# A change to a kernel

A Trainium2 kernel in raw Bass. Each change is traced through the code before it is run; then its result is given, and at the end why.

## The inputs

From the reference program:

~~~python
D_MODEL = 1024
BATCH = 1
SEQ = 256
DEPTH = 2
D_MIX = D_MODEL
C_CONV = D_MIX // 4
NSA_HEADS = 4
HEAD_DIM = 64
C_NSA = NSA_HEADS * HEAD_DIM
C_SGU = D_MIX // 4
C_POOL = D_MIX // 4
CONV_K = 31
CMP_LEN = 32
CMP_STRIDE = 16
SEL_LEN = 64
SEL_TOPK = 16
WINDOW = 512
Q_BLOCK = 128
SGU_CHUNK = 128
SGU_GROUPS = 4
POOL_WINDOWS = (2, 4, 8, 16)
FFN_DIM = 2816
FFN_CONV_K = 3
ROPE_THETA = 10000.0
RMS_EPS = 1e-6
LN_EPS = 1e-5
NEG_INF = -1e30
FORCE_SCORE = 1e6
N_IN = 2 * C_CONV + C_NSA + 6 * HEAD_DIM + 3 * NSA_HEADS + 2 * C_SGU + C_POOL
DEPTH_2 = 1
GRID_W = 64
CTX_LEN = 256
MIX_WIDTH = D_MODEL
FOURIER_HEAD_DIM = 64
FOURIER_WIDTH = MIX_WIDTH // 4
FOURIER_HEADS = FOURIER_WIDTH // FOURIER_HEAD_DIM
SSD_WIDTH = MIX_WIDTH - FOURIER_WIDTH
SSD_HEAD_DIM = 64
SSD_HEADS = SSD_WIDTH // SSD_HEAD_DIM
SSD_GROUPS = 4
SSD_STATE = 128
GROUP_STATE = SSD_GROUPS * SSD_STATE
CONV_WIDTH = 3
CHUNK = 128
D_FF = 2816
N_MOD = 9
MACARON_WEIGHT = 0.5
EPS = 1e-6
def setup_inputs(seed=0):
    out = dict(first_inputs(seed))
    for name, value in second_inputs(seed + 1).items():
        if name != "x":
            out[name + "_2"] = value
    return out
def setup_inputs(seed=0):
    import zlib
    import numpy as np
    out = dict(_drawn_inputs(seed))
    spreads = {}
    factors = {'conv_ln_b': 5.433,
     'nsa_pe_k': 8.0,
     'sgu_ln_g': 3.207,
     'sgu_ln_b': 7.948,
     'ctx_2': 41.056,
     'ada_b_2': 3.747,
     'ffn1_norm_pre_2': 3.212,
     'ffn1_norm_post_2': 3.855,
     'conv_b_2': 8.0,
     'd_skip_2': 184.833,
     'ffn2_norm_pre_2': 3.46,
     'ffn2_norm_post_2': 4.361,
     'nsa_pe_v': 2.799,
     'c_ctx_2': 5.181,
     'ssd_norm_2': 2.809}
    for name, (base, spread) in spreads.items():
        noise = np.random.default_rng([zlib.crc32(name.encode()), seed]).standard_normal(out[name].shape)
        drawn = base * np.exp(spread * noise) if base else spread * noise
        out[name] = jnp.asarray(drawn.astype(out[name].dtype))
    for name, factor in factors.items():
        out[name] = (out[name] * factor).astype(out[name].dtype)
    return out
~~~

## The kernel

This version passes the check below. Parts that the changes do not touch are left out, as marked.

~~~python
from contextlib import ExitStack
import numpy as np
import concourse.bass as bass
from concourse import mybir
from concourse.alu_op_type import AluOpType as ALU
ACT = mybir.ActivationFunctionType
F32 = mybir.dt.float32
F32R = mybir.dt.float32r
AX_X = mybir.AxisListType.X
P = 128
T = 256
D = 1024
# ... lines 13 to 20 left out
N_CMP = 15
# ... lines 22 to 45 left out
def tables():
# ... lines 47 to 49 left out
    cols["ident"] = np.eye(P)
    cols["ones"] = np.ones((P, P))
    row, col = i[:, None], i[None, :]
    cols["col_ge"] = col >= row
# ... lines 54 to 115 left out
        return at, np.ascontiguousarray(np.concatenate(parts, axis=1))
    return packed(shared), packed(cols), packed(cols2)
class Event:
    def __init__(self, sem, per=1):
        self.sem, self.per = sem, per
    def after(self, call, steps=None):
        return call * self.per + (self.per if steps is None else steps)
# ... lines 123 to 139 left out
        self.eng, self.sem, self.base, self.n = eng, sem, 0, 0
# ... lines 141 to 151 left out
def build(nc, names, ins, out, at, at1, at2):
    a = dict(zip(names, ins))
    ctx = ExitStack()
    with ctx:
        def sb(name, shape, dt=F32):
            return ctx.enter_context(nc.sbuf_tensor(name, shape, dt))
        def sem(name):
            return ctx.enter_context(nc.semaphore(name))
# ... lines 160 to 162 left out
        K = {k: tab[:, o:o + w] for k, (o, w) in at.items()}
# ... lines 164 to 177 left out
        before = nc.sbuf_bytes_remaining
        with ExitStack() as one_ctx:
            def one_(name, shape, dt=F32):
                return one_ctx.enter_context(nc.sbuf_tensor(name, shape, dt))
            vrow = one_("vrow", [R_ROWS, P])
            perow = one_("perow", [32, P])
            pecol = one_("pecol", [P, 32])
            frow = one_("frow", [88, 2, P])
            sgln = one_("sgln", [P, 2, T])
            wsp = one_("wsp", [P, 4, P])
            bsp = one_("bsp", [P, 2, P])
            cw1 = one_("cw1", [P, 32, 64])
            cw2 = one_("cw2", [P, 192])
            pw = one_("pw", [P, 2, P])
            glu = one_("glu", [P, 2, PAD + T])
            zpad = one_("zpad", [P, 2, 16 + T])
            psum2 = one_("psum2", [P, 4, 16 + T])
            gates = one_("gates", [P, 2, 12])
            hid = one_("hid", [P, 16])
            kc = one_("kc", [P, 16])
# ... lines 198 to 203 stand in the diff
            srt = one_("srt", [P, 4])
            tab1 = one_("tab1", [P, a["tables_1"].shape[1]])
            K.update({k: tab1[:, o:o + w] for k, (o, w) in at1.items()})
            size_one = before - nc.sbuf_bytes_remaining
        tab2 = sb("tab2", [P, a["tables_2"].shape[1]])
        K2 = {k: tab2[:, o:o + w] for k, (o, w) in at2.items()}
        cT = sb("cT", [P, KD, T])
        h0 = cT[:].rearrange("p k t -> p (k t)")[:, 0:GROUPS * 2 * GW].rearrange("p (g d c) -> p g d c", g=GROUPS, d=2)
# ... lines 212 to 222 left out
        with ExitStack() as turn_ctx:
            def tmp(name, shape, dt=F32):
                return turn_ctx.enter_context(nc.sbuf_tensor(name, shape, dt))
            wspT = tmp("wspT", [P, 4, P])
            aT = tmp("aT", [P, 2, T])
            sig = tmp("sig", [P, 2, T])
# ... lines 229 to 237 left out
            cbuf = tmp("cbuf", [P, 32, N_CMP])
# ... lines 239 to 241 left out
            probc = tmp("probc", [P, 8, 16])
# ... lines 243 to 248 left out
            convy = aT
        with ExitStack() as turn_ctx:
            def tmp(name, shape, dt=F32):
                return turn_ctx.enter_context(nc.sbuf_tensor(name, shape, dt))
# ... lines 253 to 256 left out
        with ExitStack() as turn_ctx:
            def tmp(name, shape, dt=F32):
                return turn_ctx.enter_context(nc.sbuf_tensor(name, shape, dt))
# ... lines 260 to 279 left out
        lin = ctx.enter_context(nc.psum_tensor("lin", [P, RING, 512], F32))
        acc = ctx.enter_context(nc.psum_tensor("acc", [P, 4, 512], F32))
        misc = ctx.enter_context(nc.psum_tensor("misc", [P, 512], F32))
# ... lines 283 to 364 left out
        m_vx = event("gate_values_turned", 2)
        m_bn = event("gate_variance_ready", 1)
        m_br = event("gate_root_ready", 1)
        m_vn = event("gate_values_centred", 1)
        m_vw = event("gate_values_ready", 1)
        m_ws = event("spatial_weights_ready", 1)
# ... lines 371 to 373 left out
        m_cy = event("conv_ready", 1)
        m_cs = event("conv_sum_ready", 2)
        m_cc = event("conv_centred", 1)
        m_cq = event("conv_squares", 1)
# ... lines 378 to 384 left out
        def mm(out_, lhsT, rhs, start=True, stop=True, **kw):
            return nc.tensor.matmul(out_, lhsT, rhs, start=start, stop=stop, **kw)
        def mm3(out_, w, xh, xl, first, last):
            wh, wl = w
            mm(out_, wh, xh, start=first, stop=False, skip_group_check=True)
            mm(out_, wh, xl, start=False, stop=False, skip_group_check=True)
            return mm(out_, wl, xh, start=False, stop=last, skip_group_check=True)
# ... lines 392 to 461 left out
        def load_gate_weights(eng, layer):
            for j, name in enumerate(("sgu_ln_g", "sgu_ln_b")):
                eng.dma_start(sgln[:, j, :], a[name][bass.ds(layer, 1), :].broadcast_to([P, T])).then_inc(s_parw, 16)
            eng.dma_start(wsp[:], one(a["sgu_w"], layer).rearrange("g t s -> t g s")).then_inc(s_parw, 16)
            for g in range(4):
                eng.dma_start(bsp[64 * (g % 2):64 * (g % 2) + 64, g // 2, :],
                             one(a["sgu_b"], layer)[g:g + 1, :].broadcast_to([64, P])).then_inc(s_parw, 16)
# ... lines 469 to 491 left out
        def root_act(act, c):
            act.wait_ge(e_ss.sem, e_ss.after(c))
            nc.scalar.activation(root[:], misc[:, 0:T], ACT.Sqrt, bias=K["eps6"], scale=1.0 / D).then_inc(e_rt.sem, 1)
# ... lines 495 to 502 left out
        def pre_act(act, c, x, x_ready, shift=None, between=None):
            for k in range(KD):
                x_ready(act, k)
                nc.scalar.activation(work[:, k, :], x[:, k, :], ACT.Square).then_inc(e_sq.sem, 1)
# ... lines 507 to 516 left out
        def pre_dve(dve, st, c, x, gain, shift=None):
# ... lines 518 to 537 left out
        def post_act(act, c, used):
            for b in range(4):
# ... lines 540 to 543 left out
                nc.scalar.activation(work[:, 2 * b:2 * b + 2, :], acc[:, b, :].rearrange("p (k t) -> p k t", k=2),
                                     ACT.Square).then_inc(e_psq.sem, 1)
            root_act(act, POST(c))
        def post_dve(dve, st, c, gain, x):
            rstd_dve(dve, st, POST(c))
            def add(k):
                dve.tensor_tensor(x[:, k, :], x[:, k, :], work[:, k, :], ALU.add).then_inc(e_xo.sem, 1)
# ... lines 551 to 558 left out
        def post_pool(pool, c, x):
            for k in range(0, KD, 2):
                pool.wait_ge(e_pt.sem, e_pt.after(c, k // 2 + 1))
                pool.tensor_tensor(x[:, k, :], x[:, k, :], work[:, k, :], ALU.add).then_inc(e_xe.sem, 1)
# ... lines 563 to 598 left out
        def ffn_pe(pe, f, n0, post, more=lambda down, j, turn: None, before_sums=lambda: None):
            def up(j, turn):
# ... lines 601 to 607 left out
                for s in range(2):
                    for k in range(KD):
                        if static and j == 0 and s == 0:
                            pe.wait_ge(e_h.sem, e_h.after(PRE_OF(f), k + 1))
                        i = mm3(lin[:, n.slot, s * T:(s + 1) * T], [t[:, s, k, :] for t in w], hhi[:, k, :],
# ... lines 613 to 628 left out
        def ffn1_act(act, f, n0, width=lambda k: CHUNK):
# ... lines 630 to 635 left out
            def step(j, turn):
                i = turn * RING + j
                static = isinstance(turn, int)
                if not (static and turn == 0 and j < 2):
                    high(i - 2, (j - 2) % RING)
                if not (static and turn == 0 and j < 1):
                    gelu(i - 1, (j - 1) % RING)
                split_high(act, n0.at(j + 2, turn))
                act.wait_ge(s_used, n0.count(j + 1) + turn * RING)
                if not (static and turn == 0):
                    act.wait_ge(e_al.sem, f * FB + i - 2)
                slot = n0.at(j).slot
                for s in range(2):
                    b = i + s * FB
                    nc.scalar.activation(taps[:, j, s, :], lin[:, slot, s * T:(s + 1) * T], ACT.Identity,
                                         bias=fcol[:, 1, bass.ds(b + 44, 1)], scale=fcol[:, 1, bass.ds(b, 1)])\
                        .then_inc(e_c0.sem, 1) if s else \
                        nc.scalar.activation(taps[:, j, s, :], lin[:, slot, s * T:(s + 1) * T], ACT.Identity,
                                             bias=fcol[:, 1, bass.ds(b + 44, 1)], scale=fcol[:, 1, bass.ds(b, 1)])
            by_threes(act, UP_CHUNKS, step)
# ... lines 656 to 658 left out
        def ffn1_dve(dve, st, f, n0):
            def step(j, turn):
                i = turn * RING + j
                split_low(dve, n0.at(j + 2, turn))
                dve.wait_ge(e_c0.sem, f * FB + i + 1)
                slot = n0.at(j).slot
                for tap in (1, 0):
                    d = 2 - tap
                    for s in range(2):
                        ins = dve.scalar_tensor_tensor(
                            out=taps[:, j, s, d:T], in0=lin[:, slot, s * T:(s + 1) * T - d],
                            scalar=fcol[:, 0, bass.ds(i + (s * FB + 44 * tap), 1)], in1=taps[:, j, s, d:T],
                            op0=ALU.mult, op1=ALU.add)
                    if tap:
                        st(ins)
                    else:
                        ins.then_inc(e_cv.sem, 1)
            by_threes(dve, UP_CHUNKS, step, st, RING)
        def ffn1_pool(pool, f, n0):
# ... lines 678 to 680 left out
            def low(i, slot):
                pool.wait_ge(e_ah.sem, f * FB + i + 1)
                pool.tensor_tensor(alo[:, bass.ds(i, 1), :].squeeze(1), prod[:, slot, :],
                                   ahi[:, bass.ds(i, 1), :].squeeze(1).bitcast(F32), ALU.subtract).then_inc(e_al.sem, 1)
            def step(j, turn):
                i = turn * RING + j
                split_low(pool, n0.at(j + 2, turn))
                if not (isinstance(turn, int) and turn == 0 and j < 2):
                    low(i - 2, (j - 2) % RING)
                if not (isinstance(turn, int) and turn == 0 and j < 1):
                    product(i - 1, (j - 1) % RING)
            by_threes(pool, UP_CHUNKS, step)
            low(FB - 2, (FB - 2) % RING)
            product(FB - 1, (FB - 1) % RING)
            low(FB - 1, (FB - 1) % RING)
        def ffn2_act(act, f, n0):
# ... lines 697 to 699 left out
            def step(j, turn):
                i = turn * RING + j
                split_high(act, n0.at(j + 2, turn))
                if not (isinstance(turn, int) and turn == 0 and j == 0):
                    high(i - 1, (j - 1) % RING)
                act.wait_ge(s_used, n0.count(j + 1) + turn * RING)
                if not (isinstance(turn, int) and turn == 0):
                    act.wait_ge(e_al.sem, f * FB + i - 2)
                nc.scalar.activation(gel[:, j, :], lin[:, n0.at(j).slot, 0:T], ACT.Silu).then_inc(e_sg.sem, 1)
            by_threes(act, UP_CHUNKS, step)
            high(FB - 1, (FB - 1) % RING)
        def ffn2_dve(dve, f, n0):
            def step(j, turn):
                split_low(dve, n0.at(j + 2, turn))
                dve.wait_ge(e_sg.sem, (f - LAYERS) * FB + turn * RING + (j + 1))
                dve.tensor_tensor(prod[:, j, :], gel[:, j, :], lin[:, n0.at(j).slot, T:2 * T], ALU.mult).then_inc(e_cv.sem, 1)
            by_threes(dve, UP_CHUNKS, step)
        def ffn2_pool(pool, f, n0):
            def low(i, slot):
                pool.wait_ge(e_ah.sem, f * FB + i + 1)
                pool.tensor_tensor(alo[:, bass.ds(i, 1), :].squeeze(1), prod[:, slot, :],
                                   ahi[:, bass.ds(i, 1), :].squeeze(1).bitcast(F32), ALU.subtract).then_inc(e_al.sem, 1)
            def step(j, turn):
                i = turn * RING + j
                split_low(pool, n0.at(j + 2, turn))
                if not (isinstance(turn, int) and turn == 0 and j == 0):
                    low(i - 1, (j - 1) % RING)
            by_threes(pool, UP_CHUNKS, step)
            low(FB - 1, (FB - 1) % RING)
        def down_split(eng, n0, split, after=2, first_steps=None):
            def step(j, turn):
                static = isinstance(turn, int)
                if not (static and RING * turn + j + 2 >= DOWN_CHUNKS + after):
                    split(eng, n0.at(UP_CHUNKS + j + 2, turn))
                if first_steps and static and turn == 0:
                    first_steps(j)
            by_threes(eng, DOWN_CHUNKS, step)
        PRE_OF = lambda f: 2 * f + 1 if f < LAYERS else 2 * f
        def turn_in_pe(pe, x):
            for q in range(4):
                for k in (2 * q, 2 * q + 1):
                    for t in range(2):
                        o = (k % 2) * T + t * P
                        i = pe.transpose(acc[:, q, o:o + P], x(t)[:, k * P:(k + 1) * P], K["ident"])
# ... lines 744 to 756 left out
        def round_scores(r):
            branch, tb, where, b = ROUNDS[r]
            keys = (tb + 1) * P
            t = acc if where == "acc" else lin
# ... lines 761 to 763 left out
        def mixer1_pe(pe, st, L, n0):
# ... lines 765 to 770 left out
            pe.transpose(misc[:, 0:R_ROWS], vrow[:], K["ident"][0:R_ROWS, 0:R_ROWS])
            pe.transpose(misc[:, 128:160], perow[:], K["ident"][0:32, 0:32])
            for j in range(2):
                i = pe.transpose(misc[:, 256 + 88 * j:256 + 88 * j + 88], frow[:, j, :], K["ident"][0:88, 0:88])
# ... lines 775 to 777 left out
            def project(j):
# ... lines 779 to 782 left out
                cols_pe(pe, n, lin[:, n.slot, :], 2,
                        (lambda k: pe.wait_ge(e_h.sem, e_h.after(2 * L, k + 1))) if j == 0 else None, width, offs)
            def scores(r):
                branch, tb, _, _ = ROUNDS[r]
                s = round_scores(r)
                for h in (0, 2, 1, 3):
                    ps, hp = heads(h)
                    i = mm(s[:, h, :], qrot[ps, hp, tb * P:(tb + 1) * P], krot[ps, branch, 0:(tb + 1) * P])
# ... lines 791 to 794 left out
            def turn(r):
                nonlocal blk
                branch, tb, _, _ = ROUNDS[r]
                pe.wait_ge(m_pb.sem, m_pb.after(L, r + 1))
                for kb in range(tb + 1):
                    if blk >= 2:
                        pe.wait_ge(m_pc.sem, m_pc.after(L, blk - 1))
                    for h in range(HEADS1):
                        i = pe.transpose(acc[:, blk % 2, h * P:(h + 1) * P], prob[:, h, kb * P:(kb + 1) * P], K["ident"])
                    i.then_inc(m_pt.sem, 1)
                    blk += 1
# ... lines 806 to 808 left out
            for j in range(2):
                mm(acc[:, 0, j * T:(j + 1) * T], K["rope_turn"], qT[:, j, :])
            for b in range(2):
                mm(acc[:, 1, b * T:(b + 1) * T], K["twice"][0:64, :], kvT[0:64, 1 + b, :])
                i = mm(acc[:, 2, b * T:(b + 1) * T], K["twice_turn"][0:64, :], kvT[0:64, 1 + b, :])
            i.then_inc(m_rope.sem, 1)
            for b in range(3):
                for t in range(2):
                    o = (2 * b + t) * P
                    dst = acc[:, 3, o:o + P] if b < 2 else misc[:, t * P:(t + 1) * P]
                    i = pe.transpose(dst, kvT[:, 1 + b, t * P:(t + 1) * P], K["ident"])
# ... lines 820 to 824 left out
            for h in range(2):
                for l in range(32):
                    q = slice(64 * h, 64 * h + 64)
                    i = mm(misc[q, 256:256 + N_CMP], cw1[q, l, :], cbuf[q, l, :], start=(l == 0), stop=(l == 31))
# ... lines 829 to 834 left out
            st(mm(misc[:, 272:272 + N_CMP], cw2[0:64, 0:P], hid[0:64, 0:N_CMP]))
            mm(misc[0:N_CMP, 288:352], hid[64:128, 0:N_CMP], cw2[64:128, 128:192]).then_inc(m_kc.sem, 1)
            scores(2)
            pe.wait_ge(m_kcc.sem, m_kcc.after(L))
            for odd in range(2):
                for t in range(2):
                    for h in (odd, 2 + odd):
                        ps, hp = heads(h)
                        o = (t * 4 + h) * 16
                        i = mm(misc[:, o:o + N_CMP], qT[ps, hp, t * P:(t + 1) * P], kc[ps, 0:N_CMP])
                if not odd:
                    st(i)
            i.then_inc(m_cmp.sem, 1)
            turn(0)
            project(6)
# ... lines 850 to 862 stand in the diff
                pe.wait_ge(m_pc.sem, m_pc.after(L, 5 + t))
# ... lines 864 to 873 stand in the diff
                    ps, hp = heads(h)
                    dst = acc[ps, 2, hp * T + t * P:hp * T + (t + 1) * P]
                    mm(dst, vc[:], pcT[0:N_CMP, t * 4 + h, :], start=True, stop=False)
                    for branch in range(2):
                        for kb in range(t + 1):
                            b = BLK[(branch, kb, t)]
# ... lines 880 to 889 stand in the diff
                for t in range(2):
                    i = mm(acc[64 * (g % 2):64 * (g % 2) + 64, 3, (g // 2) * T + t * P:(g // 2) * T + (t + 1) * P],
                           vn[:, t, 64 * g:64 * g + 64], wspT[:, g, :])
            i.then_inc(m_f.sem, 1)
            pe.wait_ge(m_pl.sem, m_pl.after(L))
# ... lines 895 to 900 stand in the diff
                cat_pe(pe, L, n0.at(MIX1_CHUNKS + p), p, p == 0, p == OUT_CHUNKS - 1)
                if p == 0:
                    pe.wait_ge(m_cq.sem, m_cq.after(L))
                    for b in range(2):
                        i = mm(misc[:, T:2 * T], K["ones"], sig[:, b, :], start=(b == 0), stop=(b == 1))
                    i.then_inc(m_cs.sem, 1)
        BLK = {(0, 0, 0): 0, (1, 0, 0): 1, (0, 0, 1): 2, (0, 1, 1): 3, (1, 0, 1): 4, (1, 1, 1): 5}
        m_cmp = event("compressed_scores", 1)
        m_cmx = event("compressed_maxima", 1)
# ... lines 910 to 917 stand in the diff
                           (sig[:], ACT.Sigmoid), (uT[:], ACT.Gelu_apprx_tanh), (vT[:], ACT.Gelu_apprx_tanh),
                           (zpad[:, :, 16:16 + T], ACT.Copy))[j]
                nc.scalar.activation(dst, src, fn).then_inc(m_ev.sem, 1)
            blk = 0
            def copies(count):
                nonlocal blk
                for _ in range(count):
                    act.wait_ge(m_pt.sem, m_pt.after(L, blk + 1))
                    nc.scalar.activation(pT[:, blk, :, :], acc[:, blk % 2, :].rearrange("p (h k) -> p h k", h=4),
                                         ACT.Copy).then_inc(m_pc.sem, 1)
                    blk += 1
            def exponentials(r):
                keys = (ROUNDS[r][1] + 1) * P
                act.wait_ge(m_mx.sem, m_mx.after(L, r + 1))
                if r:
                    act.wait_ge(m_pb.sem, m_pb.after(L, r))
                    act.wait_ge(m_pt.sem, m_pt.after(L, (0, 1, 2, 4)[r]))
                for h in range(HEADS1):
                    i = nc.scalar.activation(prob[:, h, 0:keys], sc[:, h, 0:keys], ACT.Exp, bias=mx[:, h:h + 1],
# ... lines 937 to 966 stand in the diff
            for t in range(2):
# ... lines 968 to 975 stand in the diff
                                         scale=vcol[:, R_PSC + b:R_PSC + b + 1])
            i.then_inc(m_cpool.sem, 1)
            for pos in range(3):
                done = (m_cpool, m_csg, m_cns)[pos]
# ... lines 980 to 985 stand in the diff
            act.wait_ge(m_cn.sem, m_cn.after(L))
            for b in range(2):
                i = nc.scalar.activation(work[:, b, :], convy[:, b, :], ACT.Silu, bias=vcol[:, R_CLB + b:R_CLB + b + 1],
                                         scale=vcol[:, R_CLG + b:R_CLG + b + 1])
            st(i)
            nc.scalar.activation(hhi[:, 0:2, :], work[:, 0:2, :], ACT.Copy).then_inc(m_cah.sem, 1)
            for j in (4, 5):
                split_high(act, n0.at(MIX1_CHUNKS + j))
        m_cpool = event("pool_scaled", 1)
        def mixer1_dve(dve, st, L, n0):
            def low(j):
                split_low(dve, n0.at(j), 1120 if j == 2 else CHUNK)
            low(2)
            low(3)
            dve.wait_ge(m_ev.sem, m_ev.after(L, 2))
            src = kvT[:, 0, :].rearrange("p (n l) -> p l n", l=16)
            for half in range(2):
                i = dve.tensor_tensor(cbuf[:, 16 * half:16 * half + 16, :], src[:, :, half:half + N_CMP],
                                      pecol[:, 16 * half:16 * half + 16].unsqueeze(2).broadcast_to([P, 16, N_CMP]), ALU.add)
            i.then_inc(m_cb.sem, 1)
            low(4)
            low(5)
            dve.wait_ge(m_rope.sem, m_rope.after(L))
            cos = K["cos"].unsqueeze(1).broadcast_to([P, 2, T])
            sin = K["sin"].unsqueeze(1).broadcast_to([P, 2, T])
# ... lines 1011 to 1014 left out
            st(dve.tensor_tensor(qrot[:], qrot[:], rt[:], ALU.add))
            st(dve.tensor_tensor(rt[:], bank(2), sin, ALU.mult))
            dve.tensor_tensor(krot[:], krot[:], rt[:], ALU.add).then_inc(m_qk.sem, 1)
            low(6)
            dve.wait_ge(m_ev.sem, m_ev.after(L, 5))
            dve.tensor_tensor(glu[:, :, PAD:PAD + T], aT[:], sig[:], ALU.mult).then_inc(m_glu.sem, 1)
            dve.wait_ge(m_glu.sem, m_glu.after(L))
            def conv(t0, t1):
                for k in range(t0, t1):
                    for b in range(2):
                        w = vcol[:, R_DW + 2 * k + b:R_DW + 2 * k + b + 1]
                        if k == 0:
                            i = dve.tensor_scalar(convy[:, b, :], glu[:, b, 0:T], w, vcol[:, R_DWB + b:R_DWB + b + 1],
                                                  ALU.mult, ALU.add)
                        else:
                            i = dve.scalar_tensor_tensor(out=convy[:, b, :], in0=glu[:, b, k:k + T], scalar=w,
                                                         in1=convy[:, b, :], op0=ALU.mult, op1=ALU.add)
                    st(i)
# ... lines 1033 to 1037 left out
            def highest(r):
                branch, tb, _, _ = ROUNDS[r]
                keys = (tb + 1) * P
                dve.wait_ge(m_sc.sem, m_sc.after(L, r + 1))
                if r:
                    dve.wait_ge(m_pb.sem, m_pb.after(L, r))
                s = round_scores(r)
                bar = K["bar_le"].unsqueeze(1).broadcast_to([P, 4, P])
                if tb:
                    dve.tensor_copy(sc[:, :, 0:P], s[:, :, 0:P])
                st(dve.tensor_tensor(sc[:, :, tb * P:keys], s[:, :, tb * P:keys], bar, ALU.add))
                st(dve.tensor_reduce(mx[:, 4:8], sc[:, :, 0:keys], AX_X, ALU.max))
                dve.tensor_scalar(mx[:, 0:4], mx[:, 4:8], -1.0, None, ALU.mult).then_inc(m_mx.sem, 1)
            def probabilities(r):
                branch, tb, _, _ = ROUNDS[r]
                keys = (tb + 1) * P
                dve.wait_ge(m_ex.sem, m_ex.after(L, r + 1))
                st(dve.reciprocal(gs[:, 0:4], sm[:, 0:4]))
                g = gates[:, tb, :].rearrange("p (h b) -> p h b", b=3)[:, :, 1 + branch]
# ... lines 1057 to 1069 stand in the diff
            bar = K["cmp_bar"].rearrange("p (t k) -> p t k", t=2)[:, :, 0:N_CMP]
            for t in range(2):
                i = dve.scalar_tensor_tensor(out=scc[:, 4 * t:4 * t + 4, 0:N_CMP], in0=c8[:, 4 * t:4 * t + 4, :], scalar=0.125,
                                             in1=bar[:, t:t + 1, :].broadcast_to([P, 4, N_CMP]), op0=ALU.mult, op1=ALU.add)
            st(i)
            st(dve.tensor_reduce(mx[:], scc[:, :, 0:N_CMP], AX_X, ALU.max))
            dve.tensor_tensor(scc[:, :, 0:N_CMP], scc[:, :, 0:N_CMP], mx[:].unsqueeze(2).broadcast_to([P, 8, N_CMP]),
# ... lines 1077 to 1087 stand in the diff
                                 gs[:].unsqueeze(2).broadcast_to([P, 8, N_CMP]), ALU.mult))
            seen = K["cmp_seen"].rearrange("p (t k) -> p t k", t=2)[:, :, 0:N_CMP]
            for t in range(2):
                i = dve.tensor_tensor(probc[:, 4 * t:4 * t + 4, 0:N_CMP], probc[:, 4 * t:4 * t + 4, 0:N_CMP],
                                      seen[:, t:t + 1, :].broadcast_to([P, 4, N_CMP]), ALU.mult)
# ... lines 1093 to 1099 stand in the diff
            st(i)
# ... lines 1101 to 1123 stand in the diff
                i = dve.tensor_tensor(work[:, 4 + b, :].rearrange("p (t s) -> p t s", t=2), f[:, b],
                                      bsp[:, b:b + 1, :].broadcast_to([P, 2, P]), ALU.add)
            st(i)
            dve.tensor_tensor(work[:, 4:6, :], work[:, 4:6, :], uT[:], ALU.mult).then_inc(m_csg.sem, 1)
            dve.wait_ge(m_o.sem, m_o.after(L))
# ... lines 1129 to 1134 stand in the diff
            dve.tensor_tensor(convy[:], convy[:], crstd[:].unsqueeze(1).broadcast_to([P, 2, T]), ALU.mult).then_inc(m_cn.sem, 1)
            low_branch(3)
            low(12)
            low(13)
        def mixer1_pool(pool, st, L, n0):
            for j in range(2, MIX1_CHUNKS + 3):
                split_low(pool, n0.at(j), 1120 if j == 2 else CHUNK)
                if j == MIX1_CHUNKS + 2:
# ... lines 1143 to 1145 left out
            for b in range(2):
                src = zpad[:, b, :]
                for s in range(2 * b + 2):
                    d = 1 << s
                    st(pool.tensor_tensor(psum2[:, s, d:W], src[:, d:W], src[:, 0:W - d], ALU.add))
                    src = psum2[:, s, :]
                for h in range(2):
                    q = slice(64 * h, 64 * h + 64)
                    i = pool.tensor_tensor(pooled[q, b, :], psum2[q, 2 * b + h, 16:W],
                                           K["inv_count"][q, b * T:(b + 1) * T], ALU.mult)
# ... lines 1156 to 1158 left out
            pool.wait_ge(m_vn.sem, m_vn.after(L))
            pool.wait_ge(s_parw, L * N_PARW + N_PARW)
            st(pool.tensor_tensor(vn[:], vn[:], sgln[:, 0:1, :].broadcast_to([P, 2, T]), ALU.mult))
            pool.tensor_tensor(vn[:], vn[:], sgln[:, 1:2, :].broadcast_to([P, 2, T]), ALU.add).then_inc(m_vw.sem, 1)
# ... lines 1163 to 1177 left out
        def ada_pe(pe, L, down, j, turn):
            for t, slot in ada_blocks(down, j, turn):
# ... lines 1180 to 1182 left out
                for k in range(KD):
                    i = mm(misc[:, bass.ds(2 * t + T, 2)], ada[slot][:, k, :], csil[:, :, k], start=(k == 0), stop=(k == KD - 1))
                i.then_inc(e_ad.sem, 1)
        N_P2 = 18 * 16
        def load_second_params(eng, part):
# ... lines 1188 to 1193 left out
            elif part == 1:
# ... lines 1195 to 1199 left out
                go(skip_all[:], a["d_skip_2"].broadcast_to([P, SSD_HEADS]))
            else:
                go(drow[:, 0, :], a["dt_bias_2"].rearrange("o d h -> o (d h)").broadcast_to([P, 24]))
                go(drow[:, 1, :], a["a_log_2"].rearrange("o d h -> o (d h)").broadcast_to([P, 24]))
# ... lines 1204 to 1206 left out
        def second_start_pe(pe):
            pe.wait_ge(s_p2, N_P2)
            x_updated(pe, 2 * LAYERS - 1)
            pe.transpose(misc[:, 0:V_ROWS], xrow[0:V_ROWS, 0, :], K["ident"][0:V_ROWS, 0:V_ROWS])
            pe.transpose(misc[:, P:P + V_ROWS2], xrow[0:V_ROWS2, 1, :], K["ident"][0:V_ROWS2, 0:V_ROWS2]).then_inc(t_vt.sem, 1)
        def second_start_dve(dve, st):
# ... lines 1213 to 1216 left out
            st(dve.tensor_tensor(mod[:], mod[:], xcol[:, 0, V_ADAB:V_ADAB + ADA_BLOCKS].unsqueeze(2).broadcast_to([P, ADA_BLOCKS, 2]), ALU.add))
            for g, (who, stage) in enumerate(((1, 0), (1, 1), (0, 0), (0, 1), (0, 2))):
                dve.scalar_tensor_tensor(out=gain2[:, g, :], in0=mod[:, (3 * stage + 1) * KD:(3 * stage + 2) * KD, who], scalar=1.0,
                                         in1=xcol[:, 0, 16 * stage:16 * stage + 8], op0=ALU.add, op1=ALU.mult)
# ... lines 1221 to 1246 left out
        def proj_pe(pe, n0, js, base_a, base_d, pre):
            reads = chunk_reads(js)[0]
            for idx, j in enumerate(js):
# ... lines 1250 to 1253 left out
                cols_pe(pe, n, lin[:, n.slot, :], 2 if j < 11 else 1,
                        (lambda k: pe.wait_ge(e_h.sem, e_h.after(pre, k + 1))) if idx == 0 else None,
                        256 if j < 11 else P)
        def proj_act(act, n0, js, base_d, cv_, first, dt_):
# ... lines 1258 to 1263 left out
            for idx, j in enumerate(js):
                split_high(act, n0.at(idx + 2), proj_width(js, idx + 2))
                act.wait_ge(s_used, n0.count(idx + 1))
                ps = lin[:, n0.at(idx).slot, :].rearrange("p (b t) -> p b t", b=2)
# ... lines 1268 to 1284 left out
        def proj_dve(dve, st, n0, js, base_d, cv_, first):
            q = 0
            for idx, j in enumerate(js):
# ... lines 1288 to 1292 left out
                ps = lin[:, n0.at(idx).slot, :].rearrange("p (b t) -> p b t", b=2)
                for tap in (0, 2):
                    for b in range(2):
# ... lines 1296 to 1298 left out
                        i = dve.scalar_tensor_tensor(out=cv_[:, blk - first, o], in0=ps[:, b, i_], scalar=w,
                                                     in1=cv_[:, blk - first, o], op0=ALU.mult, op1=ALU.add)
# ... lines 1301 to 1307 left out
        def steps_turned_pe(pe, c, dt_, copied):
            pe.wait_ge(p_ea, copied)
            for t in range(2):
                i = pe.transpose(misc[:, t * P:(t + 1) * P], dt_[:, t * P:(t + 1) * P], K["ident"])
            i.then_inc(d_tr.sem, 1)
        def steps_pe(pe, c):
            pe.wait_ge(d_dt.sem, d_dt.after(c))
            for t in range(2):
                for d in range(2):
                    own = (("col_lt", "col_gt"), ("col_ge", "col_le"))[c][d]
# ... lines 1318 to 1320 left out
                    i = mm(dst, K[own], small[:, DA_, t, 12 * d:12 * d + 12], start=True, stop=other is None)
                    if other is not None:
                        i = mm(dst, K["ones"], small[:, DA_, other, 12 * d:12 * d + 12], start=False, stop=True)
# ... lines 1324 to 1329 left out
        def steps_dve(dve, st, c, between=lambda: None):
# ... lines 1331 to 1333 left out
            st(dve.tensor_tensor(v(X_), ps, drow[:, 0:1, :].broadcast_to([P, 2, 24]), ALU.add))
# ... lines 1335 to 1338 left out
            st(dve.tensor_scalar(v(Z_), v(E_), 2.0, None, ALU.add))
            st(dve.reciprocal(v(Q_), v(Z_)))
# ... lines 1341 to 1343 left out
            for k in range(7, 0, -1):
                st(dve.scalar_tensor_tensor(out=v(E_), in0=v(E_), scalar=1.0 / (2 * k + 1), in1=v(Q_), op0=ALU.add, op1=ALU.mult))
            st(dve.scalar_tensor_tensor(out=v(E_), in0=v(E_), scalar=1.0, in1=v(Z_), op0=ALU.add, op1=ALU.mult))
            st(dve.scalar_tensor_tensor(out=v(DT_), in0=v(E_), scalar=2.0, in1=v(M_), op0=ALU.mult, op1=ALU.add))
            dve.wait_ge(d_a.sem, 1)
            dve.scalar_tensor_tensor(out=v(DA_), in0=v(DT_), scalar=-1.0, in1=drow[:, 2:3, :].broadcast_to([P, 2, 24]),
# ... lines 1350 to 1354 left out
        def x_turned(q0, q1):
            src = acc[:, 2 + q0 // 4] if q0 < 8 else lin[:, 0]
            return src[:, (q0 % 4) * P:(q0 % 4 + q1 - q0) * P]
        def ctx_turned_pe(pe):
            pe.wait_ge(p_si, CTX_ND)
            for t in range(2):
                for b in range(4):
                    i = pe.transpose(acc[:, t, b * P:(b + 1) * P], ctx_cv[:, 6 + b, t * P:(t + 1) * P], K["ident"])
            i.then_inc(c_bt.sem, 1)
            for t in range(2):
                for b in range(6):
                    q = 6 * t + b
                    i = pe.transpose(x_turned(q, q + 1), ctx_cv[:, b, t * P:(t + 1) * P], K["ident"])
            i.then_inc(c_xt.sem, 1)
        def ctx_state_pe(pe):
            pe.wait_ge(c_bc.sem, 1)
            pe.wait_ge(c_xw.sem, 1)
            for g in range(GROUPS):
                for d in range(2):
                    for t in range(2):
                        i = mm(acc[:, g, GW * d:GW * d + GW], btok[:, t, g * P:(g + 1) * P], xw[:, t, d, g * GW:(g + 1) * GW],
# ... lines 1376 to 1385 left out
        def ctx_state_dve(dve, st):
# ... lines 1387 to 1389 left out
            for t in range(2):
                for d in range(2):
                    w = small[:, Q_, t, 12 * d:12 * d + 12].unsqueeze(2)
                    q0 = 6 * t
                    while q0 < 6 * t + 6:
                        q1 = min(6 * t + 6, (q0 // 4 + 1) * 4)
                        ha, hb = 2 * (q0 - 6 * t), 2 * (q1 - 6 * t)
                        i = dve.tensor_tensor(xw[:, t, d, ha * 64:hb * 64].rearrange("p (h c) -> p h c", c=64),
                                              x_turned(q0, q1).rearrange("p (h c) -> p h c", c=64),
                                              w[:, ha:hb, :].broadcast_to([P, hb - ha, 64]), ALU.mult)
                        q0 = q1
            i.then_inc(c_xw.sem, 1)
        def fourier_pe(pe):
            pe.wait_ge(p_ea, CTX_NA + 1)
            for t in range(2):
                for b in range(2):
                    i = mm(acc[:, t, b * T:(b + 1) * T], uf[:, b, t * P:(t + 1) * P], K2["dft_head"])
            i.then_inc(f_p.sem, 1)
            pe.wait_ge(f_pc.sem, 1)
            for b in range(2):
                for t in range(2):
                    for part, name in enumerate(("dft_cos", "dft_sin")):
                        i = mm(acc[:, 2, b * T:(b + 1) * T], pcs[:, t, b, part * P:(part + 1) * P],
# ... lines 1413 to 1502 left out
        def mixer2_act(act, n0):
# ... lines 1504 to 1521 left out
            for p in range(6):
                act.wait_ge(x_yp.sem, p + 1)
                nc.scalar.activation(zs[:, p, :], work[:, 2 + p, :], ACT.Square).then_inc(x_sq.sem, 1)
            act.wait_ge(x_gs.sem, 1)
            nc.scalar.activation(grt[:], misc[0:4, 0:T], ACT.Sqrt, bias=K["eps6"][0:4, :], scale=1.0 / GW).then_inc(x_gr.sem, 1)
# ... lines 1527 to 1534 left out
        def mixer2_dve(dve, st, n0):
            steps_dve(dve, st, 1, lambda: split_low(dve, n0.at(2)))
            dve.wait_ge(x_xt.sem, 1)
            dve.tensor_copy(xtok[:].rearrange("p t c -> p (t c)"), lin[:].rearrange("p b c -> p (b c)")).then_inc(x_xc.sem, 1)
# ... lines 1539 to 1561 left out
            for h in range(SSD_HEADS):
# ... lines 1563 to 1574 left out
                dve.scalar_tensor_tensor(out=m[:, 1, P:T], in0=e[:, T + P:2 * T], scalar=dt(1, 0), in1=m[:, 1, P:T],
                                         op0=ALU.mult, op1=ALU.add).then_inc(x_m.sem, 1)
# ... lines 1577 to 1586 left out
            dve.reciprocal(grs[:], grt[:]).then_inc(x_gi.sem, 1)
# ... lines 1588 to 1657 left out
        def _(pe):
# ... lines 1659 to 1661 left out
            pe.transpose(misc[:, 0:16], crow[:], K["ident"][0:16, 0:16]).then_inc(e_ct, 1)
# ... lines 1663 to 1881 left out
~~~

## The check

Each version is built for the chip and then run in the instruction-level simulator with its race detector on. The run must end, and the outputs must be finite and agree with the reference within bounds. A version can fail by a data race, a semaphore race, a deadlock, NaN or inf, wrong values, a read of memory that it has not written, or a refusal by the build. The simulator fills memory that was never written with NaN and refuses most reads of bytes that still belong to an earlier tile. The race detector takes semaphore waits and drains, with what follows from them, as order. Queue order serves between TensorE's matmuls and transposes, except in the row-tile case below; on another engine it does not order a compute instruction's write after an earlier compute instruction's read, whatever the distance. It also counts as data races, when nothing orders them, two engines on one PSUM bank and 32-partition quadrant, reads included; two matmuls from different row tiles of one tiling mode into one bank and quadrant; and two Pool instructions in which different Q7 cores both read or both write the same 16 partitions, the cores being counted from each operand's start partition. A wait on an engine's compute instruction covers its earlier compute instructions. Most reads of SBUF or PSUM bytes last written under another tensor's name are refused, padding included.

## Change 1, to the kernel above

~~~diff
--- before.py
+++ after.py
@@ -198,6 +198,7 @@
             vc = one_("vc", [N_CMP, 64])
             mx = one_("mx", [P, 8])
             sm = one_("sm", [P, 8])
+            smc = one_("smc", [P, 8])
             gs = one_("gs", [P, 8])
             bns = one_("bns", [P, 2, 6])
             mv = one_("mv", [P, 2, 2])
@@ -850,13 +851,16 @@
             turn(1)
             pe.wait_ge(m_mx.sem, m_mx.after(L, 3))
             scores(3)
+            turn(2)
             project(7)
             pe.wait_ge(m_ev.sem, m_ev.after(L, 7))
             for t in range(2):
                 for b in range(2):
                     i = pe.transpose(lin[:, 2, t * T + b * P:t * T + (b + 1) * P], vT[:, b, t * P:(t + 1) * P], K["ident"])
             i.then_inc(m_vx.sem, 1)
-            turn(2)
+            for g in range(4):
+                i = pe.transpose(lin[:, 0, g * P:(g + 1) * P], wsp[:, g, :], K["ident"])
+            i.then_inc(m_vx.sem, 1)
             turn(3)
             pe.wait_ge(m_pcr.sem, m_pcr.after(L))
             for t in range(2):
@@ -864,10 +868,6 @@
                 for h in range(HEADS1):
                     i = pe.transpose(acc[0:N_CMP, t, h * P:(h + 1) * P], probc[:, t * 4 + h, 0:N_CMP], K["ident"])
                 i.then_inc(m_pt.sem, 1)
-            pe.wait_ge(m_cy.sem, m_cy.after(L))
-            for b in range(2):
-                i = mm(misc[:, 0:T], K["ones"], convy[:, b, :], start=(b == 0), stop=(b == 1))
-            i.then_inc(m_cs.sem, 1)
             pe.wait_ge(m_pc.sem, m_pc.after(L, 8))
             for t in range(2):
                 for h in range(HEADS1):
@@ -880,10 +880,6 @@
                             i = mm(dst, vtok[:, 2 * branch + kb, :], pT[:, b, h, :], start=False,
                                    stop=(branch == 1 and kb == t))
             i.then_inc(m_o.sem, 1)
-            pe.wait_ge(m_vn.sem, m_vn.after(L))
-            for g in range(4):
-                i = pe.transpose(lin[:, 2, g * P:(g + 1) * P], wsp[:, g, :], K["ident"])
-            i.then_inc(m_vx.sem, 1)
             pe.wait_ge(m_ws.sem, m_ws.after(L))
             pe.wait_ge(m_vw.sem, m_vw.after(L))
             for g in range(4):
@@ -895,6 +891,10 @@
             for b in range(2):
                 i = mm(lin[:, 0, b * T:(b + 1) * T], pw[:, b, :], pooled[:, b, :])
             i.then_inc(m_pm.sem, 1)
+            pe.wait_ge(m_cy.sem, m_cy.after(L))
+            for b in range(2):
+                i = mm(misc[:, 0:T], K["ones"], convy[:, b, :], start=(b == 0), stop=(b == 1))
+            i.then_inc(m_cs.sem, 1)
             pe.wait_ge(m_csg.sem, m_csg.after(L))
             pe.wait_ge(m_cns.sem, m_cns.after(L))
             for p in range(OUT_CHUNKS):
@@ -910,8 +910,9 @@
         m_cex = event("compressed_exponentials", 1)
         m_pcr = event("compressed_probabilities", 1)
         def mixer1_act(act, st, L, n0):
-            def step(j):
+            def split(j):
                 split_high(act, n0.at(j + 2), 1120 if j + 2 == 2 else CHUNK)
+            def take(j):
                 act.wait_ge(s_used, n0.count(j + 1))
                 src = lin[:, n0.at(j).slot, :].rearrange("p (b t) -> p b t", b=2)
                 dst, fn = ((qT[:], ACT.Copy), (kvT[:, 0:2, :], ACT.Copy), (kvT[:, 2:4, :], ACT.Copy), (aT[:], ACT.Copy),
@@ -937,30 +938,35 @@
                                              accum_out=sm[:, h:h + 1])
                 i.then_inc(m_ex.sem, 1)
             for j in range(4):
-                step(j)
+                split(j)
+                take(j)
             act.wait_ge(m_tr.sem, m_tr.after(L))
             nc.scalar.activation(vtok[:], acc[:, 3, :].rearrange("p (b c) -> p b c", b=4)[:, :, 64:128], ACT.Copy)
             nc.scalar.activation(gates[:], misc[:, 0:2 * P].rearrange("p (t c) -> p t c", t=2)[:, :, 116:128],
                                  ACT.Sigmoid).then_inc(m_vt.sem, 1)
-            step(4)
+            split(4)
+            take(4)
             act.wait_ge(m_hid.sem, m_hid.after(L))
             nc.scalar.activation(hid[:, 0:N_CMP], misc[:, 256:256 + N_CMP], ACT.Gelu_apprx_tanh).then_inc(m_hg.sem, 1)
-            step(5)
+            split(5)
+            exponentials(0)
+            take(5)
             act.wait_ge(m_kc.sem, m_kc.after(L))
             nc.scalar.activation(kc[:, 0:N_CMP], misc[:, 272:272 + N_CMP], ACT.Copy)
             nc.scalar.activation(vc[:], misc[0:N_CMP, 288:352], ACT.Copy).then_inc(m_kcc.sem, 1)
-            exponentials(0)
             copies(1)
             exponentials(1)
-            step(6)
+            split(6)
+            take(6)
             copies(1)
             exponentials(2)
             act.wait_ge(m_cmx.sem, m_cmx.after(L))
             nc.scalar.activation(probc[:, :, 0:N_CMP], scc[:, :, 0:N_CMP], ACT.Exp).then_inc(m_cex.sem, 1)
-            step(7)
+            copies(2)
+            split(7)
+            exponentials(3)
+            take(7)
             split_high(act, n0.at(MIX1_CHUNKS + 2))
-            copies(2)
-            exponentials(3)
             copies(2)
             act.wait_ge(m_bn.sem, m_bn.after(L))
             nc.scalar.activation(srt[:, 0:2], mv[:, :, 1], ACT.Sqrt, bias=K["eps5"]).then_inc(m_br.sem, 1)
@@ -968,8 +974,6 @@
                 act.wait_ge(m_pt.sem, m_pt.after(L, 7 + t))
                 nc.scalar.activation(pcT[0:N_CMP, 4 * t:4 * t + 4, :], acc[0:N_CMP, t, :].rearrange("p (h k) -> p h k", h=4),
                                      ACT.Copy).then_inc(m_pc.sem, 1)
-            act.wait_ge(m_cc.sem, m_cc.after(L))
-            nc.scalar.activation(sig[:], convy[:], ACT.Square).then_inc(m_cq.sem, 1)
             act.wait_ge(m_pm.sem, m_pm.after(L))
             for b in range(2):
                 i = nc.scalar.activation(work[:, 6 + b, :], lin[:, 0, b * T:(b + 1) * T], ACT.Copy,
@@ -980,6 +984,8 @@
                 act.wait_ge(done.sem, done.after(L))
                 p = OUT1_ORDER[pos]
                 nc.scalar.activation(hhi[:, 2 * p:2 * p + 2, :], work[:, 2 * p:2 * p + 2, :], ACT.Copy).then_inc(m_cah.sem, 1)
+            act.wait_ge(m_cc.sem, m_cc.after(L))
+            nc.scalar.activation(sig[:], convy[:], ACT.Square).then_inc(m_cq.sem, 1)
             split_high(act, n0.at(MIX1_CHUNKS + 3))
             act.wait_ge(m_cs.sem, m_cs.after(L, 2))
             nc.scalar.activation(croot[:], misc[:, T:2 * T], ACT.Sqrt, bias=K["eps5"], scale=1.0 / T).then_inc(m_cr.sem, 1)
@@ -1057,13 +1063,13 @@
                 st(dve.tensor_tensor(gs[:, 4:8], gs[:, 0:4], g, ALU.mult))
                 dve.tensor_tensor(prob[:, :, 0:keys], prob[:, :, 0:keys],
                                   gs[:, 4:8].unsqueeze(2).broadcast_to([P, 4, keys]), ALU.mult).then_inc(m_pb.sem, 1)
-            conv(0, 8)
+            conv(0, 7)
             low(7)
             highest(0)
-            conv(8, 11)
+            conv(7, 12)
             probabilities(0)
             highest(1)
-            conv(11, 14)
+            conv(12, 15)
             probabilities(1)
             dve.wait_ge(m_cmp.sem, m_cmp.after(L))
             c8 = misc[:, 0:P].rearrange("p (r k) -> p r k", r=8)[:, :, 0:N_CMP]
@@ -1077,11 +1083,12 @@
                               ALU.subtract).then_inc(m_cmx.sem, 1)
             low(8)
             highest(2)
-            conv(14, 18)
+            conv(15, 18)
             probabilities(2)
+            highest(3)
             dve.wait_ge(m_cex.sem, m_cex.after(L))
-            st(dve.tensor_reduce(sm[:], probc[:, :, 0:N_CMP], AX_X, ALU.add))
-            st(dve.reciprocal(gs[:], sm[:]))
+            st(dve.tensor_reduce(smc[:], probc[:, :, 0:N_CMP], AX_X, ALU.add))
+            st(dve.reciprocal(gs[:], smc[:]))
             g = gates[:].rearrange("p t (h b) -> p (t h) b", b=3)[:, :, 0]
             st(dve.tensor_tensor(gs[:], gs[:], g, ALU.mult))
             st(dve.tensor_tensor(probc[:, :, 0:N_CMP], probc[:, :, 0:N_CMP],
@@ -1093,7 +1100,8 @@
             i.then_inc(m_pcr.sem, 1)
             low(9)
             conv(18, 22)
-            highest(3)
+            probabilities(3)
+            low(10)
             dve.wait_ge(m_vx.sem, m_vx.after(L, 1))
             for t in range(2):
                 i = dve.bn_stats(bns[:, t, :], lin[:, 2, t * T:(t + 1) * T])
@@ -1101,23 +1109,18 @@
             for t in range(2):
                 i = dve.bn_aggr(mv[:, t, :], bns[:, t, :])
             i.then_inc(m_bn.sem, 1)
+            dve.wait_ge(m_vx.sem, m_vx.after(L, 2))
+            dve.tensor_tensor(wspT[:], lin[:, 0, :].rearrange("p (g t) -> p g t", g=4),
+                              K["col_ge"].unsqueeze(1).broadcast_to([P, 4, P]), ALU.mult).then_inc(m_ws.sem, 1)
             conv(22, 25)
-            probabilities(3)
-            low(10)
-            conv(25, 31)
-            dve.sem_inc(m_cy.sem, 1)
             dve.wait_ge(m_br.sem, m_br.after(L))
             st(dve.reciprocal(srt[:, 2:4], srt[:, 0:2]))
             for t in range(2):
                 i = dve.tensor_scalar(vn[:, t, :], lin[:, 2, t * T:(t + 1) * T], mv[:, t, 0:1], srt[:, 2 + t:3 + t],
                                       ALU.subtract, ALU.mult)
             i.then_inc(m_vn.sem, 1)
-            dve.wait_ge(m_cs.sem, m_cs.after(L, 1))
-            dve.scalar_tensor_tensor(out=convy[:], in0=misc[:, 0:T].unsqueeze(1).broadcast_to([P, 2, T]), scalar=-1.0 / T,
-                                     in1=convy[:], op0=ALU.mult, op1=ALU.add).then_inc(m_cc.sem, 1)
-            dve.wait_ge(m_vx.sem, m_vx.after(L, 2))
-            dve.tensor_tensor(wspT[:], lin[:, 2, :].rearrange("p (g t) -> p g t", g=4),
-                              K["col_ge"].unsqueeze(1).broadcast_to([P, 4, P]), ALU.mult).then_inc(m_ws.sem, 1)
+            conv(25, 31)
+            dve.sem_inc(m_cy.sem, 1)
             dve.wait_ge(m_f.sem, m_f.after(L))
             f = acc[:, 3, :].rearrange("p (b t s) -> p b t s", b=2, t=2)
             for b in range(2):
@@ -1129,6 +1132,9 @@
             dve.tensor_copy(work[:, 2:4, :], acc[:, 2, :].rearrange("p (b t) -> p b t", b=2)).then_inc(m_cns.sem, 1)
             for pos in range(3):
                 low_branch(pos)
+            dve.wait_ge(m_cs.sem, m_cs.after(L, 1))
+            dve.scalar_tensor_tensor(out=convy[:], in0=misc[:, 0:T].unsqueeze(1).broadcast_to([P, 2, T]), scalar=-1.0 / T,
+                                     in1=convy[:], op0=ALU.mult, op1=ALU.add).then_inc(m_cc.sem, 1)
             low(11)
             dve.wait_ge(m_cr.sem, m_cr.after(L))
             st(dve.reciprocal(crstd[:], croot[:]))
~~~

### Trace

**Step 1. Hunks in order.**
- a: adds `smc` [P, 8] fp32, 32 bytes per partition.
- b: PE `turn(2)` moves before `project(7)`. The four `wsp` transposes move up, from lin bank 2 to lin bank 0, right after the `vT` transposes.
- c: the first `convy` sum (misc 0:T, `m_cs` 1) leaves its place behind the `pcT` transposes.
- d: PE wait `m_vn` and the old `wsp` block go.
- e: the `m_cy` wait and the sum return after `m_pm`.
- f: ACT `step` splits into `split` and `take`.
- g: ACT `exponentials(0)` moves before `take(5)`. `copies(2)` and `exponentials(3)` move before `take(7)`.
- h: the ACT Square moves after the three `m_cah` copies.
- i: DVE conv pieces become 0-7, 7-12, 12-15, 15-18, 18-22, 22-25, 25-31.
- j: DVE `highest(3)` goes before `m_cex`; the compressed sums use `smc`.
- k: DVE `probabilities(3)`, `low(10)` and `wspT` go earlier, and `m_cy` follows `vn`.
- l: the mean subtraction goes after `low_branch(0..2)`.

**Step 2. `smc`.** DVE writes it with `st(dve.tensor_reduce(smc[:], ...))` and reads it next in `reciprocal(gs[:], smc[:])`, the same 8 columns. `probc[:, :, 0:15]` reduced over X gives [P, 8], which matches. The write is under its own name and waited on.

**Step 3. Is `sm` free for `exponentials(3)`?** It writes `sm[:, 0:4]` through `accum_out`, after waits on `m_mx` 4, `m_pb` 3 and `m_pt` 4. `probabilities(2)` reads `sm` before its `m_pb` 3 increment. `probabilities(3)` reads `sm[:, 0:4]` after `m_ex` 4. The compressed sum no longer touches `sm`, so moving `exponentials(3)` beside it collides with nothing.

**Step 4. `highest(3)` before `m_cex`.** It waits `m_sc` 4 and `m_pb` 3, then writes `sc` and `mx`. ACT's reads of `sc` and `mx` in round 2 end at `m_ex` 3, which `probabilities(2)` waited for. Could `scc` share bytes with `sc`? Its declaration is left out, but `highest(2)` already writes `sc` 0:256 after `m_cmx` without `m_cex`, so sharing would have raced in the passing kernel. The read of `gs[:, 4:8]` in `probabilities(2)` is covered by the `m_pb` 3 wait before `reciprocal(gs[:])`. The later `gs` readers in the compressed part are under `st`.

**Step 5. Banks.** lin has RING banks; acc has 4 and misc 1, so eight banks give RING = 3. Chunks 5, 6, 7 stand in banks 2, 0, 1. PE waits `m_ev.after(L, 7)`, which is `take(0)` to `take(6)`. Bank 2 (chunk 5) and bank 0 (chunk 6, `vT`) are thus both read out before either transpose group. `wsp` fills 4 × 128 = 512 columns, exactly bank 0. ACT's `take(7)` reads bank 1 and DVE's `bn_stats` reads bank 2, so neither meets PE in bank 0. Could round 3 scores lie in bank 0? They take 4 × 256 fp32, two banks. If those are adjacent, bank 0 brings bank 1, which `project(7)` overwrote in the old order without waiting for `highest(3)`. The lines of `round_scores` that give the slice are left out.

**Step 6. Bank 0 and bank 2 afterwards.** The `pw` matmul overwrites bank 0 after PE waited `m_ws`, which DVE's `wspT` instruction increments on completion. Bank 2's last reader is now the `vn` instruction. PE's direct `m_vn` wait is gone, but PE waits `m_vw`, which Pool raises after `pool.wait_ge(m_vn.sem, ...)`. Later users of bank 2 stand behind that.

**Step 7. Are the bytes of `wsp` in SBUF?** The load counts on `s_parw`. The removed `m_vn` wait did not give that order: DVE raises `m_vn` with no printed `s_parw` wait, and Pool waits `s_parw` itself only after `m_vn`. From `turn(0)` up to the `wsp` transposes, no other printed wait of PE brings it either. Its source therefore lies in earlier, omitted code that the diff leaves alone, probably in PE's parameter waits.

**Step 8. `m_vx`.** Two increments per layer, both by PE. DVE waits for 1, reads bank 2, then for 2, reads bank 0. One incrementing queue completes in order, so no count is ambiguous.

**Step 9. Waits around rounds 0 to 2.** ACT: `split(5)` (chunk 7), `exponentials(0)`, `take(5)`. DVE reaches `highest(0)` through `m_ev` 5 = `take(4)` and `low(7)`, which can follow `split(5)`. A cycle would need PE to wait for `take(5)` before `scores(0)`. Those PE lines are partly left out; nothing printed does so. `m_kcc` is waited after `scores(2)`, and the kernel printed no early need for `m_ev` 6. `take(6)` follows `project(6)`, which follows `turn(0)` and `m_pb` 1.

**Step 10. Rounds 2 and 3.** `turn(2)`: blocks 2 and 3 need `m_pc` 1 and 2, given before `exponentials(2)`, and `m_pb` 3. DVE gives `m_pb` 3 after `m_ex` 3. ACT then passes `m_cmx`, `copies(2)` at `m_pt` 3 and 4, chunk 9's split (slot 0, free after `project(6)`), and `exponentials(3)` at `m_mx` 4. DVE's `low(9)` needs that split, `probabilities(3)` needs `m_ex` 4, `low(10)` needs chunk 10's split after `take(7)`. PE's `project(7)` needs nothing later than `m_pb` 3. `turn(3)` blocks 4 and 5 need `m_pc` 3 and 4, then `m_pc` 5 and 6 come from ACT's last `copies(2)`. The chain runs.

**Step 11. The variance part.** DVE raises `m_bn` after `m_vx` 1; ACT answers `m_br` before waiting `m_pt` 7. DVE's read of `mv` is ordered by `m_br`, itself after `m_bn`. The write of `vn` precedes conv(25, 31); Pool and PE then reach `m_vw`.

**Step 12. The conv tail.** The pieces cover taps 0 to 30 once. `st(i)` ends each tap, so `sem_inc(m_cy)` marks finished data. PE: `m_f`, `m_pm`, wait `m_cy`, `m_cs` 1. DVE: `m_f`, `m_csg`, `m_o`, `m_cns`, three `low_branch`, `m_cs` 1, `m_cc`. ACT: three `m_cah`, `m_cc`, Square, `m_cq`, split of chunk 11. PE waits `m_cq` only after output chunk 8 (p = 0), which frees slot 2 for chunk 11. DVE's `low(11)` comes after `m_cc`. No cycle appears.

**Step 13. misc.** PE's write of misc T:2T shares a bank with DVE's read of 0:T. The read ends at `m_cc`, ACT squares, PE waits `m_cq`: ordered. The earlier `c8` read precedes `m_cy`. Square overwrites `sig`, whose `glu` reader finished long before.

**Step 14. Weighing.** The riskiest new access is the `wsp` transpose into lin bank 0, closed by `m_ev.after(L, 7)` before and `m_ws` after. The remaining doubts are omitted PE lines around `scores(0)` (a hang if they wait for `take(5)`) and the omitted `s_parw` wait. No printed line gives a fault; the forecast is a pass.

Verdict before the run: it passes the check (chance of passing: 82 in 100).

### Result

The version passed the check.

## Why change 1 passed

A near version failed with a data race:

~~~text
RaceCondition: Single-core race (core 0)
WRITE(sm) without proper synchronization with prior op WRITE(sm) which is DVE instruction #103, but this WRITE is only synchronized with DVE instructions through #102.
Prior Instruction I-11515 : DVE TensorReduce wait:S[compressed_exponentials]>=1 out=[dt.float32@sm_set:[[8, 128], [1, 8]]] in=[dt.float32@probc_set:[[128, 128], [16, 8], [1, 15]]] op=AluOpType.add axis=AxisListType.X  update:S[dve_own_steps]++1
[cut]
~~~

From that version to this one:

~~~diff
--- before.py
+++ after.py
@@ -199,4 +199,5 @@
             mx = one_("mx", [P, 8])
             sm = one_("sm", [P, 8])
+            smc = one_("smc", [P, 8])
             gs = one_("gs", [P, 8])
             bns = one_("bns", [P, 2, 6])
@@ -1087,6 +1088,6 @@
             highest(3)
             dve.wait_ge(m_cex.sem, m_cex.after(L))
-            st(dve.tensor_reduce(sm[:], probc[:, :, 0:N_CMP], AX_X, ALU.add))
-            st(dve.reciprocal(gs[:], sm[:]))
+            st(dve.tensor_reduce(smc[:], probc[:, :, 0:N_CMP], AX_X, ALU.add))
+            st(dve.reciprocal(gs[:], smc[:]))
             g = gates[:].rearrange("p t (h b) -> p (t h) b", b=3)[:, :, 0]
             st(dve.tensor_tensor(gs[:], gs[:], g, ALU.mult))
~~~

The change is most easily broken at `sm`. It moves `highest(3)` in front of the compressed softmax sums, so DVE raises `m_mx` for round 3 before it reduces `probc`. On ACT, `exponentials(3)` waits for `m_mx` 4, `m_pb` 3 and `m_pt` 4, then writes `accum_out=sm[:, h:h + 1]`. None of these waits covers a DVE instruction that comes after `highest(3)`.

The line that keeps this right is `st(dve.tensor_reduce(smc[:], ...))`, with `reciprocal(gs[:], smc[:])` after it: the compressed sums have their own 8 columns. The last reader of `sm` before the write of `exponentials(3)`, `probabilities(2)`, reads it before `m_pb` 3.

The near version reduced into `sm[:]`. Its message names the earlier write, the DVE TensorReduce #103 waiting on `compressed_exponentials`, and says that the later WRITE(sm) is synchronized only through #102. That later writer is not printed; it is likely an activation of `exponentials(3)`, and #102 likely the last instruction of `highest(3)`. Only `smc` differs between the two versions.

Before the change, `highest(3)` came after the compressed sums and `m_pcr`, so `m_mx` 4 covered the reduce and the reciprocal. The rule, that a wait on an engine's compute instruction covers its earlier compute instructions, is in the check's text, and the message shows that the wait did not cover a later one.

On a chip. No chip run of this version is shown, and a pass in the simulator leaves that open.

The trace in hindsight. The forecast was right. Step 3 decided it: it gives the waits of `exponentials(3)` as `m_mx` 4, `m_pb` 3 and `m_pt` 4, and notes that the compressed sum no longer touches `sm`. Step 2 confirms that `smc` is written before it is read.

Step 5 rested on left-out lines for the place of the round 3 scores and for the waits inside `project`; step 7 guessed where PE waits for `s_parw`; step 9 could not see the PE waits around the first scores. The pass in the simulator leaves no race or hang from these three. Step 4 inferred that `scc` and `sc` are apart, which the run agrees with.

To carry over. When a signalling step is moved ahead of other work on its engine, list the buffers that this work still writes or reads, and check that the engine woken by the signal, before another wait covers that work, neither writes them nor reads those that the work still writes, scratch such as an `accum_out` target included.
